# A change to a kernel

A Trainium2 kernel in raw Bass for eight cores. Each change is traced through the code before it is run; then its result is given, and at the end why.

## The inputs

From the reference program:

~~~python
D_MODEL = 1024
BATCH = 8
SEQ = 2048
DEPTH = 1
MEM_TOKENS = 256
MLSTM_WIDTH = D_MODEL
MLSTM_HEADS = 4
MLSTM_HEAD_DIM = MLSTM_WIDTH // MLSTM_HEADS
MLSTM_CONV = 4
MLSTM_QKV_BLOCK = 4
MLSTM_CHUNK = 64
MOBA_WIDTH = D_MODEL // 2
MOBA_HEADS = 4
MOBA_HEAD_DIM = MOBA_WIDTH // MOBA_HEADS
MOBA_BLOCK = 256
MOBA_TOP_K = 3
MOBA_QUERY_GROUP = 32
MEM_WIDTH = D_MODEL // 2
MEM_HEADS = 4
MEM_HEAD_DIM = MEM_WIDTH // MEM_HEADS
MIX_WIDTH = MLSTM_WIDTH + MOBA_WIDTH + MEM_WIDTH
IN_SPLITS = (MLSTM_WIDTH, MLSTM_WIDTH, MOBA_WIDTH, MOBA_WIDTH, MOBA_WIDTH, MOBA_WIDTH, MEM_WIDTH, MEM_WIDTH)
IN_WIDTH = 2 * MLSTM_WIDTH + 4 * MOBA_WIDTH + 2 * MEM_WIDTH
ROPE_THETA = 10000.0
DEEPNORM_ALPHA = (2 * DEPTH) ** 0.25
DEEPNORM_BETA = (8 * DEPTH) ** -0.25
LN_EPS = 1e-5
def setup_inputs(seed: int = 0) -> dict:
    key = jax.random.key(seed)
    ks = jax.random.split(key, 20)
    f32 = jnp.float32
    nrm = lambda k, shp: jax.random.normal(k, shp, dtype=f32)
    x = nrm(ks[0], (BATCH, SEQ, D_MODEL))
    mem = nrm(ks[1], (BATCH, MEM_TOKENS, D_MODEL))
    positions = jnp.broadcast_to(jnp.arange(SEQ, dtype=jnp.int32)[None, :], (BATCH, SEQ))
    w_in = nrm(ks[2], (D_MODEL, IN_WIDTH)) * D_MODEL ** -0.5
    mlstm_conv_w = nrm(ks[3], (MLSTM_CONV, MLSTM_WIDTH)) * MLSTM_CONV ** -0.5
    mlstm_conv_b = 0.01 * nrm(ks[4], (MLSTM_WIDTH,))
    nblk = MLSTM_WIDTH // MLSTM_QKV_BLOCK
    bshape = (nblk, MLSTM_QKV_BLOCK, MLSTM_QKV_BLOCK)
    mlstm_wq = nrm(ks[5], bshape) * MLSTM_QKV_BLOCK ** -0.5
    mlstm_wk = nrm(ks[6], bshape) * MLSTM_QKV_BLOCK ** -0.5
    mlstm_wv = nrm(ks[7], bshape) * MLSTM_QKV_BLOCK ** -0.5
    mlstm_w_gates = nrm(ks[8], (3 * MLSTM_WIDTH, 2 * MLSTM_HEADS)) * (3 * MLSTM_WIDTH) ** -0.5
    b_i = 0.1 * nrm(ks[9], (MLSTM_HEADS,))
    b_f = jnp.linspace(3.0, 6.0, MLSTM_HEADS, dtype=f32) + 0.01 * nrm(ks[10], (MLSTM_HEADS,))
    mlstm_b_gates = jnp.concatenate([b_i, b_f])
    mlstm_norm_g = 1.0 + 0.02 * nrm(ks[11], (MLSTM_WIDTH,))
    mlstm_skip = 1.0 + 0.02 * nrm(ks[12], (MLSTM_WIDTH,))
    w_mem_kv = nrm(ks[13], (D_MODEL, 2 * MEM_WIDTH)) * D_MODEL ** -0.5
    w_out = nrm(ks[14], (MIX_WIDTH, D_MODEL)) * MIX_WIDTH ** -0.5 * DEEPNORM_BETA
    ln_g = 1.0 + 0.02 * nrm(ks[15], (D_MODEL,))
    ln_b = 0.02 * nrm(ks[16], (D_MODEL,))
    return {'x': x, 'mem': mem, 'positions': positions, 'w_in': w_in,
            'mlstm_conv_w': mlstm_conv_w, 'mlstm_conv_b': mlstm_conv_b,
            'mlstm_wq': mlstm_wq, 'mlstm_wk': mlstm_wk, 'mlstm_wv': mlstm_wv,
            'mlstm_w_gates': mlstm_w_gates, 'mlstm_b_gates': mlstm_b_gates,
            'mlstm_norm_g': mlstm_norm_g, 'mlstm_skip': mlstm_skip,
            'w_mem_kv': w_mem_kv, 'w_out': w_out, 'ln_g': ln_g, 'ln_b': ln_b}
~~~

## The kernel

This version passes the check below. Parts that the changes do not touch are left out, as marked.

~~~python
import numpy as np
from contextlib import ExitStack
import concourse.bass as bass
import concourse.mybir as mybir
from concourse.bass_utils import run_bass_kernel_spmd
F32 = mybir.dt.float32
BF16 = mybir.dt.bfloat16
I32 = mybir.dt.int32
AF = mybir.ActivationFunctionType
ALU = mybir.AluOpType
AX = mybir.AxisListType
P = 128
# ... lines 13 to 27 left out
    def inc(self, *label):
        self.n += 1
        if self.first:
            assert label not in self.at, (self.name, label)
            self.at[label] = self.n * self.step
        assert self.at[label] == self.n * self.step, (self.name, label)
        return self.sem, self.step
# ... lines 35 to 53 left out
    def is_full(self, key):
        return self.full[self.of[key]], self.nth[key]
    def is_free(self, key):
        return self.free[self.of[key]], self.nth[key]
# ... lines 58 to 65 left out
    def wait_ge(self, sem, value):
        if self.seen.get(sem.name, 0) < value:
            self.eng.wait_ge(sem, value)
            self.seen[sem.name] = value
# ... lines 70 to 75 left out
    for c, it in main:
# ... lines 77 to 83 left out
def make_plan():
    MM = 0.2147
    plan = []
    wl = [("xm", 0, 0), ("xm", 1, 0), ("k", 0, 0), ("v", 0, 0)]
    for j in range(4):
        wl += [("zm", 0, j), ("zm", 1, j)]
        if j < 3:
            wl += [("xm", 0, j + 1), ("xm", 1, j + 1), ("k", 0, j + 1), ("v", 0, j + 1)]
    wl += [("km", 0, 0), ("vm", 0, 0), ("q", 0, 0), ("qc", 0, 0)]
    for T in range(4):
        wl += [("za", 0, T), ("zc", 0, T)] + ([("q", 0, T + 1), ("qc", 0, T + 1)] if T < 3 else [])
    last = {"xm": 8, "zm": 8, "vm": 2}
    def tile(kind, c, j):
        n = 2 * MM * (0.5 if kind == "km" else 1.0)
        ev = [(n, ("pj", kind, c, j, s)) for s in range(4)]
        if c % 4 == min(4, last.get(kind, 4)) - 1:
            g = wl.index((kind, c // 4, j))
            if g + 3 < len(wl):
                ev.append((0, ("ldw", g + 3)))
# ... lines 103 to 107 left out
    def xm_conv(j):
        ev = [(0, ("halo", j))] if j else []
        for c in range(9):
            if c < 8:
                ev += tile("xm", c, j)
# ... lines 113 to 124 left out
        for kind, c in (("v", 0), ("k", 1), ("v", 1)):
# ... lines 126 to 131 left out
    plan += [e for _, e in [(0, ("trv", 0, k)) for k in range(4)] + xm_conv(0) + [(0, ("tra", 0)), (0, ("G",))] + gates(0)]
    N = [(i, h) for i in range(16) for h in range(4)]
    for j in range(4):
        main = []
        for n in range(16):
# ... lines 137 to 149 left out
            if j:
                if n == 1:
                    main.append((0, ("st1", j - 1)))
                if 2 <= n < 6:
                    main.append((0, ("hn", j - 1, n - 2)))
# ... lines 155 to 157 left out
                if 3 <= n < 7:
                    main.append((0.5, ("tr", j - 1, n - 3)))
# ... lines 160 to 162 left out
        for c in range(8):
            fill += tile("zm", c, j)
            if j < 3 and c % 2 == 1:
                fill.append((0, ("trv", j + 1, c // 2)))
        fill.append((0, ("ldx", j + 2)))
        if j < 3:
            fill += xm_conv(j + 1) + [(0, ("tra", j + 1))] + gates(j + 1)
        else:
            fill += tiles("km", 0) + tiles("vm", 0) + tiles("q", 0) + tiles("qc", 0)
# ... lines 172 to 181 left out
    for idx, it in enumerate(items):
# ... lines 183 to 193 left out
    for T in range(4):
        plan += [e for _, e in tiles("za", T) + tiles("zc", T)] + [("ldx", 4 + T + 2)] * (T < 2)
# ... lines 196 to 198 left out
        if T == 0:
            main += [(0, ("st1", 3)), (0, ("st2", 3)), (0, ("hn", 3, 0))]
            extra = [[(0.5, ("tr", 3, h))] + ([(0, ("hn", 3, h + 1))] if h < 3 else []) for h in range(4)]
            extra[3] += [(0, ("spill", 3)), (0, ("ldln",)), (0, ("ldwo",)), (0, ("kmb",)), (0, ("ldcat", 0))]
# ... lines 203 to 238 left out
                        o2.append(sel[k // step])
                o = o2
            fill += o
        if T < 3:
            fill += tiles("qc", T + 1)
        plan += weave(main, fill)
    plan.append(("ldr",))
    for i in range(12, 16):
        plan += [e for _, e in osl(i)]
    plan.append(("ln2", 15))
    return plan, wl, items, heads
def build_nc(counts):
    nc = bass.Bass("TRN2", target_bir_lowering=False)
    def din(name, shape, dt=F32):
        return nc.dram_tensor(name, list(shape), dt, kind="ExternalInput").ap()
    xT_d = din("xT", [DM, NT])
    x_d = din("x", [NT, DM])
    memT_d = din("memT", [DM, 256])
    pos_d = din("pos", [1, NT], I32)
    w_in_d = din("w_in", [DM, INW])
    w_kv_d = din("w_kv", [DM, 1024])
    w_out_d = din("w_out", [2048, DM])
    convw_d = din("convw", [P, 8, 4])
    convb_d = din("convb", [P, 8])
    wq_d = din("wq_bd", [P, 8, P])
    wk_d = din("wk_bd", [P, 8, P])
    wv_d = din("wv_bd", [P, 8, P])
    wg_d = din("wg", [P, 24, 8])
    wqT_d = din("wqT_bd", [P, 8, P])
    wkT_d = din("wkT_bd", [P, 8, P])
    wvT_d = din("wvT_bd", [P, 8, P])
    bg_d = din("bg", [1, 8])
    ng_d = din("normg", [P, 8])
    sk_d = din("skip", [P, 8])
    lng_d = din("ln_g", [1, DM])
    lnb_d = din("ln_b", [1, DM])
    invf_d = din("invf", [P, 1])
# ... lines 276 to 281 stand in the diff
    xT_v = xT_d.rearrange("(kc p) t -> p kc t", p=P)
    memT_v = memT_d.rearrange("(kc p) t -> p kc t", p=P)
    PLAN, WL, ITEMS, HEADS = make_plan()
    W_COL = {"xm": 0, "zm": 1024, "q": 2048, "k": 2560, "v": 3072, "za": 3584, "qc": 4096, "zc": 4608}
    with ExitStack() as es:
        ARENA_BYTES = 206 * 1024 - 4800
        arena = es.enter_context(nc.sbuf_tensor("arena", [P, ARENA_BYTES // 2], BF16))
        ps = [es.enter_context(nc.psum_tensor("ps%d" % k, [P, 512], F32)) for k in range(8)]
        def view(off, shape, dt=BF16):
            esz = 2 if dt == BF16 else 4
            n = 1
            for s_ in shape[1:]:
                n *= s_
            nbytes = n * esz
            assert off % 4 == 0 and off + nbytes <= ARENA_BYTES, (off, nbytes)
            ap = arena[0:shape[0], off // 2: (off + nbytes) // 2]
            if dt != BF16:
                ap = ap.bitcast(dt)
            if len(shape) == 3:
                ap = ap.rearrange("p (a b) -> p a b", a=shape[1])
            elif len(shape) == 4:
                ap = ap.rearrange("p (a b c) -> p a b c", a=shape[1], b=shape[2])
            return ap
        def sb(name, shape, dt):
            return es.enter_context(nc.sbuf_tensor(name, shape, dt))
        ident = sb("ident", [P, P], BF16)
        onesb = sb("onesb", [P, P], BF16)
        ones32 = sb("ones32", [P, P], F32)
        U32 = sb("U32", [P, P], F32)
        triT = sb("triT", [P, P], BF16)
        triAB = sb("triAB", [P, 512], BF16)
        esel = sb("esel", [8, 8, P], BF16)
        one1 = sb("one1", [P, 1], F32)
        eps1 = sb("eps1", [P, 1], F32)
        bgrow = sb("bg_s", [P, 8], F32)
        invf = sb("invf_s", [P, 1], F32)
        convw = sb("convw_s", [P, 8, 4], F32)
# ... lines 319 to 326 left out
        WR = [view(32768 + 8192 * s_, [P, 8, 512]) for s_ in range(3)]
        X = [view(57344 + 8192 * s_, [P, 8, 512]) for s_ in range(2)]
# ... lines 329 to 348 left out
        SM = view(188720, [P, 2, P])
        WQB, WKB, WVB = [view(189232 + 2048 * s_, [P, 8, P]) for s_ in range(3)]
        DIAG = view(195376, [P, 8, 4, P])
        o = 203568
        GB = view(o, [P, 8, 16])
        WX = [view(o + 256 + 256 * s_, [P, 64], F32) for s_ in range(2)]
        GT = view(o + 768, [P, 64], F32)
        GI = view(o + 1024, [P, 4, 8], F32)
        LF = view(o + 1152, [P, 16], F32)
        ST6 = view(o + 1216, [P, 16, 6], F32)
        MV = [view(o + 1600 + 128 * s_, [P, 16, 2], F32) for s_ in range(2)]
        V2, RSTD, NMR = [view(o + 1856 + 64 * s_, [P, 16], F32) for s_ in range(3)]
        MEMT = view(83968, [P, 8, 256])
        KMT = view(88064, [P, 4, 256])
        VM = view(90112, [P, 2, 512])
        QA = [view(100448, [P, 4, 512]), view(92208, [P, 4, 512])]
        QC = view(104544, [P, 4, 512])
        WO = view(108640, [P, 16, 1024])
        XROW = [view(141408, [P, DM], F32), view(145504, [P, DM], F32), view(0, [P, DM], F32), view(4096, [P, DM], F32)]
        LNG, LNB = view(96304, [P, DM], F32), view(149600, [P, DM], F32)
        T2 = view(192816, [P, 2, 512], F32)
        GSB = view(157872, [P, 16, 8], F32)
        TOP8 = view(158384, [P, 16, 8], F32)
        SELB = view(158896, [P, 16, 8])
        ST4 = view(159152, [P, 2, 12], F32)
        MV4 = view(159248, [P, 2, 2], F32)
        SC4 = view(159264, [P, 2, 4], F32)
        CATHI = view(159920, [P, 2, 8 * 512])
        CATHI = [CATHI[:, s_, :].rearrange("p (c t) -> p c t", c=8) for s_ in range(2)]
        E = view(176304, [P, 4, 512])
        ESUM = view(180400, [P, 2, 512], F32)
        RDEN = view(184496, [P, 2, 512], F32)
        OSB = view(188720, [P, 2, 512], F32)
        CATA = [view(196912, [P, 8, 512])] * 3 + [view(73728, [P, 8, 512])]
        SELT = [view(83968, [8, 4, 512]), view(153776, [8, 4, 512])]
        def sig(name, step=1):
            return Sig(nc, es, counts, name, step)
# ... lines 386 to 391 stand in the diff
        d_bd, d_bdT = sig("d_bd", 16), sig("d_bdT", 16)
        d_mem, d_wo, d_ln = sig("d_mem", 16), sig("d_wo", 16), sig("d_ln", 16)
        d_cats, d_catl = sig("d_cats", 16), [sig("d_catl%d" % k, 16) for k in range(2)]
        d_xr = [sig("d_xr%d" % k, 16) for k in range(4)]
        d_y = [sig("d_y%d" % k, 16) for k in range(4)]
        consts, pads, dw = sig("consts"), sig("pads"), sig("dw")
        trig_v, trig_a = sig("trig_v"), sig("trig_a")
        rot = sig("rot")
        halo = sig("halo")
        glog, gvec, wx = sig("glog"), sig("gvec"), sig("wx")
        cbf, skipx = sig("cbf"), sig("skipx")
        st, stat_v, stat_a = sig("st"), sig("stat_v"), sig("stat_a")
        hn, tgd, outm = sig("hn"), sig("tgd"), sig("outm")
        km, top, gscore = sig("km"), sig("top"), sig("gscore")
        pv, esum = sig("pv"), sig("esum")
        rdn, gated = sig("rdn"), sig("gated")
        lnv, lna = sig("lnv"), sig("lna")
# ... lines 409 to 414 stand in the diff
        def xslot(kind, j):
            n = j if kind in ("xm", "zm", "k", "v") else 4 + j
            return n, n % 2
        def by_act(kind, c):
            return c % 4 != 3 if kind == "xm" else kind in ("qc", "v", "vm") or (kind == "km" and c % 2 == 1)
        def item_head(idx):
            kind, T, h = ITEMS[idx][0:3]
            return 8 * T + h + (0 if kind == "m" else 4)
        def by_pe(g):
            return g % 8 < 4 or g < 8
        def row_slot(i):
            return i % 2 if i < 14 else i - 12
        def tot_slot(i, h):
            return (4 * i + h) % 20
        def uses(ev):
            kind, a = ev[0], ev[1:]
            if kind == "pj":
                return [a[0:3]] if a[3] == 0 else [], [a[0:3]] if a[3] == 3 else []
            if kind == "gate":
                return [("gate", a[0])] if a[1] == 0 else [], [("gate", a[0])] if a[1] == 3 else []
            if kind == "O":
                return [ev[0:3]] if a[2] == 0 else [], [ev[0:3]] if a[2] == 3 else []
            if kind == "D":
                both = [ev + (0,), ev + (1,)]
                return both, both
            if kind == "sc":
                return [("s", a[0])], [("s", a[0])]
            if kind == "pv":
                g = item_head(a[0])
                own = [("o", g)] + ([("den", g)] if by_pe(g) else [])
                return own if a[0] == HEADS[g][0] else [], own if a[0] == HEADS[g][-1] else []
            if kind == "den":
                return ([], []) if by_pe(a[0]) else ([ev], [ev])
            if kind in ("conv", "G", "cum", "U", "S", "num", "tr", "sg", "sT"):
                return [ev], [ev]
            return [], []
        BANK, ended, going = {}, [-8 + b for b in range(8)], set()
        for n, ev in enumerate(PLAN):
            begins, ends = uses(ev)
            for u in begins:
                BANK[u] = min((b for b in range(8) if b not in going), key=lambda b: ended[b])
                going.add(BANK[u])
            for u in ends:
                going.remove(BANK[u])
                ended[BANK[u]] = n + 0.1 * ends.index(u)
        LAST_M = {T: max(k for k, it in enumerate(ITEMS) if it[0] == "m" and it[1] == T) for T in range(4)}
        LAST_I = {T: max(k for k, it in enumerate(ITEMS) if it[1] == T) for T in range(4)}
        with nc.Block() as block:
            @block.tensor
            def _(pe):
                w = Waits(pe)
                def acquire(b, key):
                    prev = bank.turn(b, key)
                    if prev is not None:
                        w.wait_ge(*bank.is_free(prev))
                def project(kind, c, j, s):
                    key = (kind, c, j)
                    b = BANK[key]
                    g, sl = wslot(kind, c, j)
# ... lines 474 to 486 stand in the diff
                        if kind == "v":
                            mm = pe.matmul(ps[b][:], X[j % 2][:, kc, sl128[c]], WR[sl][:, kc, :], start=kc == 0, stop=kc == 7)
                        elif kind == "km":
                            mm = pe.matmul(ps[b][:, 0:256], WR[sl][:, kc, cs], MEMT[:, kc, :], start=kc == 0, stop=kc == 7)
                        elif kind == "vm":
                            mm = pe.matmul(ps[b][:], MEMT[:, kc, cs], WR[sl][:, kc, :], start=kc == 0, stop=kc == 7)
                        else:
                            mm = pe.matmul(ps[b][:], WR[sl][:, kc, cs], X[xslot(kind, j)[1]][:, kc, :], start=kc == 0, stop=kc == 7)
                    if s == 3:
                        mm.then_inc(*bank.filled(key))
                def conv(c, j):
                    b = BANK["conv", c, j]
                    w.wait_ge(*dw[c])
                    w.wait_ge(*(halo[j] if j else pads["xm"]))
                    w.wait_ge(*bank.is_free(("xm", c, j)))
                    acquire(b, ("conv", c, j))
                    for tap in range(4):
                        mm = pe.matmul(ps[b][:], DIAG[:, c, tap, :], XM[j % 2][:, c, tap:tap + 512], start=tap == 0, stop=tap == 3)
                    mm.then_inc(*bank.filled(("conv", c, j)))
                def gate_weights():
                    w.wait_ge(*d_bdT["wg"])
                    b = BANK["G",]
                    acquire(b, ("G",))
                    for c in range(8):
                        pe.matmul(ps[b][:, 16 * c:16 * c + 8], WT32[0][:, c, :], WG32[:, c, :], start=True, stop=False)
                        pe.matmul(ps[b][:, 16 * c:16 * c + 8], WT32[1][:, c, :], WG32[:, 8 + c, :], start=False, stop=True)
                        mm = pe.matmul(ps[b][:, 16 * c + 8:16 * c + 16], WT32[2][:, c, :], WG32[:, 16 + c, :], start=True, stop=True)
                    mm.then_inc(*bank.filled(("G",)))
                def gate(j, ci):
                    b = BANK["gate", j]
                    if ci == 0:
                        w.wait_ge(*bank.is_free(("G",)))
                        for c in range(8):
                            w.wait_ge(*bank.is_free(("conv", c, j)))
                        acquire(b, ("gate", j))
                    for c in range(8):
# ... lines 523 to 577 left out
                def transposes(j, h):
                    w.wait_ge(*consts["last"])
                    b = BANK["tr", j, h]
                    acquire(b, ("tr", j, h))
                    pT = ps[b][:].bitcast(BF16)
                    for ci in range(4):
                        w.wait_ge(*hn[j, h, ci])
                        for ec in range(2):
                            mm = pe.transpose(pT[:, ci * 256 + ec * P:ci * 256 + (ec + 1) * P], HN[:, ci, ec * P:(ec + 1) * P], ident[:])
                    mm.then_inc(*bank.filled(("tr", j, h)))
                def scores(idx):
# ... lines 589 to 592 left out
                    if kind == "m":
                        w.wait_ge(*bank.is_free(("km", h, 0)))
                        w.wait_ge(*bank.is_free(("qc", h, T)))
# ... lines 596 to 619 left out
                def values(idx):
# ... lines 621 to 640 left out
                            mm.then_inc(*bank.filled(("den", g)))
                    if kind == "m":
                        w.wait_ge(*bank.is_free(("vm", half, 0)))
                        mm = pe.matmul(ps[bo][:], VM[:, half, h * P:(h + 1) * P], e, start=first, stop=last)
                    elif kind == "w":
                        w.wait_ge(*bank.is_free(("v", (2 * n + half) % 4, (2 * n + half) // 4)))
                        mm = pe.matmul(ps[bo][:], VA[:, 2 * n + half, h * P:(h + 1) * P], e, start=first, stop=False)
                    else:
                        w.wait_ge(*bank.is_free(("v", 3, n // 2)))
                        for hf in range(2):
                            mm = pe.matmul(ps[bo][:, 256:512], VA[:, 2 * n + hf, h * P:(h + 1) * P], e[:, hf * 256:(hf + 1) * 256], start=False, stop=hf == 1)
                    mm.then_inc(*(bank.filled(("o", g)) if last else pv.inc(idx)))
                def denominator(g):
                    if not by_pe(g):
                        b = BANK["den", g]
                        acquire(b, ("den", g))
                        w.wait_ge(*esum[HEADS[g][-1]])
                        pe.matmul(ps[b][:], ones32[:], ESUM[:, g % 2, :], start=True, stop=True).then_inc(*bank.filled(("den", g)))
                def sel_gate(T):
                    b = BANK["sg", T]
                    acquire(b, ("sg", T))
                    w.wait_ge(*km["mean"])
                    for h in range(4):
                        w.wait_ge(*rot["q", h, T])
                        for q4 in range(4):
                            mm = pe.matmul(ps[b][:, (4 * h + q4) * 8:(4 * h + q4 + 1) * 8], QA[T % 2][:, h, sl128[q4]], kmb[:, h, :], start=True, stop=True)
                    mm.then_inc(*bank.filled(("sg", T)))
                def sel_turn(T, h):
                    b = BANK["sT", T, h]
                    acquire(b, ("sT", T, h))
                    w.wait_ge(*gscore["pen", T])
                    for q4 in range(4):
                        mm = pe.transpose(ps[b][:].bitcast(BF16)[0:8, sl128[q4]], SELB[:, 4 * h + q4, :], ident[:])
                    mm.then_inc(*bank.filled(("sT", T, h)))
                def output(i, half, s):
                    T = i // 4
# ... lines 677 to 683 stand in the diff
                        src = CATA[T][:, kc, sl128[i % 4]] if kc < 8 else CATHI[T % 2][:, kc - 8, sl128[i % 4]]
                        mm = pe.matmul(ps[b][:], src, WO[:, kc, half * 512:(half + 1) * 512], start=kc == 0, stop=kc == 15)
                    if s == 3:
                        mm.then_inc(*bank.filled(("O", i, half)))
                for ev in PLAN:
                    kind, a = ev[0], ev[1:]
                    if kind == "pj":
                        project(*a)
                    elif kind == "conv":
                        conv(*a)
                    elif kind == "G":
                        gate_weights()
                    elif kind == "gate":
                        gate(*a)
                    elif kind == "cum":
                        cumulate(*a)
                    elif kind == "U":
                        unit(*a)
                    elif kind == "S":
                        m_scores(*a)
                    elif kind == "D":
                        m_delta(*a)
                    elif kind == "num":
                        m_num(*a)
                    elif kind == "tr":
                        transposes(*a)
                    elif kind == "sc":
                        scores(*a)
                    elif kind == "pv":
                        values(*a)
                    elif kind == "den":
                        denominator(*a)
                    elif kind == "sg":
                        sel_gate(*a)
                    elif kind == "sT":
                        sel_turn(*a)
# ... lines 720 to 722 left out
            def _(act):
                w = Waits(act)
                def evacuate(kind, c, j):
                    key = (kind, c, j)
                    src = ps[BANK[key]]
                    if kind in ("zm", "za", "zc"):
                        w.wait_ge(*bank.is_full(key))
                        if kind == "zm":
                            dst = CATM[j % 2][:, c, :]
                            if j >= 2:
                                w.wait_ge(*d_cats[j - 2])
                        else:
                            dst = CATHI[j % 2][:, c + (4 if kind == "zc" else 0), :]
# ... lines 736 to 742 left out
                    elif by_act(kind, c):
                        w.wait_ge(*bank.is_full(key))
                        if kind == "xm":
# ... lines 746 to 750 left out
                        elif kind == "qc":
                            dst, src_ = QC[:, c, :], src[:]
                            if j == 0:
                                w.wait_ge(*bank.is_free(("tr", 2, 3)))
                            else:
                                w.wait_ge(*bank.is_full(("s", LAST_M[j - 1])))
                        elif kind == "km":
# ... lines 758 to 761 left out
                def conv(c, j):
                    w.wait_ge(*bank.is_full(("conv", c, j)))
                    w.wait_ge(*d_small["skip"])
                    if j >= 2:
                        w.wait_ge(*bank.is_free(("tr", j - 2, 3)))
# ... lines 767 to 816 left out
                def stat_root(j):
# ... lines 818 to 820 left out
                    if j:
                        w.wait_ge(*hn[j - 1, 3, 3])
                    act.activation(out=RSTD, in_=V2, func=AF.Exp, scale=-0.5).then_inc(*stat_a.inc("rstd", j))
                def normalise(j, h):
                    w.wait_ge(*stat_v["nmr", j])
                    prev = (j, h - 1) if h else (j - 1, 3)
                    if prev[0] >= 0:
                        w.wait_ge(*bank.is_full(("tr",) + prev))
                    for ci in range(4):
                        n = 4 * ci + h
                        act.activation(out=HN[:, ci, :], in_=TOT[:, tot_slot(4 * j + ci, h), 0:256], func=AF.Identity, scale=RSTD[:, n:n + 1], bias=NMR[:, n:n + 1]).then_inc(*hn.inc(j, h, ci))
# ... lines 832 to 856 left out
                def sel_turn(T, h):
                    w.wait_ge(*bank.is_full(("sT", T, h)))
                    if T == 2:
                        w.wait_ge(*bank.is_full(("vm", 1, 0)))
# ... lines 861 to 868 left out
                for ev in PLAN:
                    kind, a = ev[0], ev[1:]
                    if kind == "pj" and a[3] == 3:
# ... lines 872 to 874 left out
                    elif kind == "tra":
# ... lines 876 to 888 left out
                    elif kind == "hn":
# ... lines 890 to 901 left out
            def _(dve):
# ... lines 903 to 930 left out
                def evacuate(kind, c, j):
# ... lines 932 to 945 left out
                    elif kind in ("xm", "km") and not by_act(kind, c):
                        w.wait_ge(*bank.is_full(key))
                        if kind == "xm":
# ... lines 949 to 953 left out
                def carry(j):
                    for c in range(8):
                        w.wait_ge(*bank.is_free(("xm", c, j - 1)))
                    if j >= 2:
                        w.wait_ge(*bank.is_full(("conv", 7, j - 2)))
                    dve.tensor_copy(XM[j % 2][:, :, 0:3], XM[(j - 1) % 2][:, :, 512:515]).then_inc(*halo.inc(j))
# ... lines 960 to 1036 left out
                def stat_mean(j):
                    w.wait_ge(*stat_a["rstd", j])
                    if j:
                        w.wait_ge(*hn[j - 1, 3, 3])
                    dve.scalar_tensor_tensor(NMR, MV[j % 2][:, :, 0], -1.0, RSTD, ALU.mult, ALU.mult).then_inc(*stat_v.inc("nmr", j))
                def transposes(j, h):
                    pT = ps[BANK["tr", j, h]][:].bitcast(BF16).rearrange("p (ci ec t) -> p ci ec t", ci=4, ec=2)
                    w.wait_ge(*bank.is_full(("tr", j, h)))
                    w.wait_ge(*skipx[j, h, 1])
                    for ec in range(2):
# ... lines 1047 to 1052 left out
                        stt.then_inc(*(tgd.inc(j, h) if ec == 0 else bank.freed(("tr", j, h))))
                def block_sums(j):
                    for h in range(4):
                        w.wait_ge(*rot["k", h, j])
                        dve.tensor_reduce(km32[:, h, 2 * j:2 * j + 2], KA[:, h, 512 * j:512 * j + 512].rearrange("p (n k) -> p n k", n=2), AX.X, ALU.add).then_inc(*km.inc("sum", h, j))
                def block_means():
                    w.wait_ge(*km["sum", 3, 3])
                    dve.tensor_scalar(kmb[:], km32[:], 1.0 / 256.0, None, ALU.mult).then_inc(*km.inc("mean"))
# ... lines 1061 to 1079 left out
                def denominator(g):
# ... lines 1081 to 1084 left out
                    w.wait_ge(*bank.is_free(("zc", hh, T) if hh < 4 else ("za", hh - 4, T)))
# ... lines 1086 to 1133 left out
                for ev in PLAN:
# ... lines 1135 to 1137 left out
                    elif kind == "pj" and a[3] == 3:
                        evacuate(*a[0:3])
                    elif kind == "halo":
# ... lines 1141 to 1154 left out
                        m_stats(*a)
                    elif kind == "st1":
                        stat_square(*a)
                    elif kind == "st2":
                        stat_mean(*a)
                    elif kind == "tr":
                        transposes(*a)
                    elif kind == "kmr":
                        block_sums(*a)
                    elif kind == "kmb":
                        block_means()
                    elif kind == "pv":
                        values(*a)
                    elif kind == "den":
                        denominator(*a)
                    elif kind == "sg":
                        sel_gate(*a)
                    elif kind == "smax":
                        sel_max(*a)
                    elif kind == "spen":
                        sel_penalty(*a)
                    elif kind == "O" and a[2] == 3:
                        output(*a[0:2])
                    elif kind == "ln1":
                        row_stats(*a)
                    elif kind == "ln2":
                        row_scale(*a)
            @block.gpsimd
            def _(pool):
                w = Waits(pool)
                def load(s, label, dst, src):
                    pool.dma_start(out=dst, in_=src).then_inc(*s.inc(*label))
                def band(t, pattern, base, op=ALU.is_ge):
                    pool.affine_select(out=t, in_=t, pattern=pattern, compare_op=op, fill=0.0, base=base, channel_multiplier=-1).then_inc(*consts.inc(consts.n))
                def load_weights(g):
                    kind, part, j = WL[g]
# ... lines 1191 to 1196 stand in the diff
                        src = w_in_v[:, :, W_COL[kind] + 512 * part:W_COL[kind] + 512 * part + 512]
# ... lines 1198 to 1205 stand in the diff
                    load(d_pos, (j,), POS, pos_d[:, 512 * j:512 * j + 512].partition_broadcast(P))
                def rotate(kind, c, j):
                    key = (kind, c, j)
                    w.wait_ge(*bank.is_free(key))
                    if kind == "k":
                        dst = KA[:, c, 512 * j:512 * j + 512]
                    else:
                        dst = QA[j % 2][:, c, :]
                        if j == 0:
                            w.wait_ge(*bank.is_free(("tr", 2, 3)))
                        elif j == 1:
                            w.wait_ge(*bank.is_full(("U", 15, 5)))
                        else:
                            w.wait_ge(*bank.is_full(("s", LAST_I[j - 2])))
                    pool.tensor_tensor(dst, RT1, RT2, ALU.add).then_inc(*rot.inc(*key))
                def m_copy(i, h):
                    w.wait_ge(*bank.is_free(("D", i, h, 0)))
                    w.wait_ge(*bank.is_free(("D", i, h, 1)))
                    w.wait_ge(*bank.is_full(("num", i, h)))
                    pool.tensor_copy(CBF[:, h, :, 0:257], C32[:, h, :, 0:257]).then_inc(*cbf.inc(i, h))
                def gated_out(j, h):
                    for ec in range(2):
                        c = 2 * h + ec
                        w.wait_ge(*(tgd[j, h] if ec == 0 else bank.is_free(("tr", j, h))))
                        w.wait_ge(*bank.is_free(("zm", c, j)))
                        pool.tensor_tensor(CATM[j % 2][:, c, :], TG[:, ec, :], CATM[j % 2][:, c, :], ALU.mult).then_inc(*outm.inc(j, h, ec))
                load(d_x[0], ("lo",), X[0][:, 0:4, :], xT_v[:, 0:4, 0:512])
                load(d_w0[0], ("w",), WR[0][:, :, 0:P], w_in_v[:, :, 0:P])
                load(d_x[0], (0,), X[0][:, 4:8, :], xT_v[:, 4:8, 0:512])
                for c in range(1, 4):
                    load(d_w0[c], ("w",), WR[0][:, :, c * P:(c + 1) * P], w_in_v[:, :, c * P:(c + 1) * P])
                pool.memset(ident[:], 1.0).then_inc(*consts.inc("one", "ident"))
                w.wait_ge(*consts["one", "ident"])
                pool.affine_select(out=ident[:], in_=ident[:], pattern=[[1, P]], compare_op=ALU.is_equal, fill=0.0, base=0, channel_multiplier=-1).then_inc(*consts.inc("ident"))
                pool.memset(XM[0][:, :, 0:3], 0.0).then_inc(*pads.inc("xm"))
                load_weights(1)
                load_pos(0)
                load(d_bd, ("q",), WQB[:], wq_d)
                load(d_bd, ("k",), WKB[:], wk_d)
                load(d_bd, ("v",), WVB[:], wv_d)
                load_weights(2)
                load_x(1)
                for t in (onesb, ones32, one1, U32, triT, triAB, esel):
                    pool.memset(t[:], 1.0).then_inc(*consts.inc("one", t.name))
                pool.memset(eps1[:], LN_EPS).then_inc(*consts.inc("eps"))
                w.wait_ge(*consts["eps"])
                band(U32[:], [[1, P]], 0)
                band(triT[:], [[1, P]], 0)
                band(triAB[:, 0:256], [[1, 256]], 0)
                band(triAB[:, 256:512], [[1, 256]], -128)
                band(esel[:], [[1, 8], [0, P]], 0, ALU.is_equal)
                pool.memset(negm[:], 0.0).then_inc(*consts.inc("neg"))
                w.wait_ge(*consts["neg"])
                pool.tensor_scalar(triAB[:], triAB[:], -1.0, 30000.0, ALU.add, ALU.mult).then_inc(*consts.inc("tri"))
                for j in range(4, 8):
                    pool.memset(negm[:].rearrange("p h (j r c) -> p h j r c", j=4, r=2)[:, :, j - 4, :, j:8], -1e30).then_inc(*(consts.inc("last") if j == 7 else consts.inc("neg", j)))
                pool.memset(C32, 0.0).then_inc(*pads.inc("C"))
                for s_ in range(2):
# ... lines 1264 to 1273 stand in the diff
                        rotate(*a[0:3])
                    elif kind == "cb":
                        m_copy(*a)
                    elif kind == "tr":
                        gated_out(*a)
                    elif kind == "ldm":
# ... lines 1280 to 1296 stand in the diff
                def load_trig(T):
                    w.wait_ge(*d_trs[3])
                    w.wait_ge(*bank.is_free(("q", 3, T - 1) if T else ("k", 3, 3)))
                    sp.dma_start(out=TRIG, in_=trig_d[T]).then_inc(*d_trl.inc(T))
                def spill_out(j):
                    w.wait_ge(*outm[j, 3, 1])
                    sp.dma_start(out=catm_d[j], in_=CATM[j % 2]).then_inc(*d_cats.inc(j))
                def load_out(T):
                    w.wait_ge(*d_cats[T])
                    if T == 0:
                        w.wait_ge(*hn[3, 3, 3])
                    elif T < 3:
                        w.wait_ge(*bank.is_full(("O", 4 * T - 1, 1)))
                    else:
                        w.wait_ge(*rot["q", 3, 3])
                    sp.dma_start(out=CATA[T], in_=catm_d[T]).then_inc(*d_catl[T // 3].inc(T))
                def store_row(i):
                    s_ = row_slot(i)
                    w.wait_ge(*lnv["y", i])
                    sp.dma_start(out=y_d[sl128[i], :], in_=XROW[s_]).then_inc(*d_y[s_].inc(i))
                    if i + 2 < 14:
                        w.wait_ge(*d_y[s_][i])
                        load_row(i + 2)
                small = [(invf, invf_d), (convw, convw_d), (convb, convb_d), (normg, ng_d), (bgrow, bg_d.partition_broadcast(P)), (skipv, sk_d)]
                for n, (dst, src) in enumerate(small):
                    sp.dma_start(out=dst[:], in_=src).then_inc(*(d_small.inc("skip") if n == 5 else d_small.inc(n)))
                w.wait_ge(*d_w[1][1])
                for n, (dst, src) in enumerate([(WT32[0], wqT_d), (WT32[1], wkT_d), (WT32[2], wvT_d), (WG32, wg_d)]):
# ... lines 1325 to 1331 stand in the diff
                    elif kind == "spill":
                        spill_out(*a)
                    elif kind == "ldcat":
                        load_out(*a)
                    elif kind == "ldln":
                        w.wait_ge(*hn[3, 3, 3])
                        w.wait_ge(*bank.is_full(("U", 15, 5)))
                        sp.dma_start(out=LNG, in_=lng_d.partition_broadcast(P)).then_inc(*d_ln.inc("g"))
                        sp.dma_start(out=LNB, in_=lnb_d.partition_broadcast(P)).then_inc(*d_ln.inc("b"))
                        load_row(0)
                        load_row(1)
                    elif kind == "ldr":
                        w.wait_ge(*bank.is_full(("s", LAST_I[3])))
                        load_row(14)
                        load_row(15)
                    elif kind == "ln2":
                        store_row(*a)
                for i in range(12, 16):
                    w.wait_ge(*d_y[row_slot(i)][i])
    return nc
def build():
    counts = {}
    build_nc(counts)
    return build_nc(counts)
def _prep_shared(inp):
    f = np.float32
    sh = {}
    sh["w_in"] = np.ascontiguousarray(inp["w_in"], dtype=f)
    sh["w_kv"] = np.ascontiguousarray(inp["w_mem_kv"], dtype=f)
    sh["w_out"] = np.ascontiguousarray(inp["w_out"], dtype=f)
    sh["convw"] = np.ascontiguousarray(np.asarray(inp["mlstm_conv_w"], dtype=f).T.reshape(8, P, 4).transpose(1, 0, 2))
    sh["convb"] = np.ascontiguousarray(np.asarray(inp["mlstm_conv_b"], dtype=f).reshape(8, P).T)
    def bd(w):
        w = np.asarray(w, dtype=f)
        full = np.zeros((8, P, P), dtype=f)
        for g in range(256):
            c, r = divmod(g * 4, P)
# ... lines 1369 to 1413 left out
~~~

## The check

Each version is built for the chip and then run in the instruction-level simulator with its race detector on. The run must end, and the outputs must be finite and agree with the reference within bounds. A version can fail by a data race, a semaphore race, a deadlock, NaN or inf, wrong values, a read of memory that it has not written, or a refusal by the build. The simulator fills memory that was never written with NaN and refuses most reads of bytes that still belong to an earlier tile.

## Change 1, to the kernel above

~~~diff
--- before.py
+++ after.py
@@ -276,6 +276,9 @@
     y_d = nc.dram_tensor("y", [NT, DM], F32, kind="ExternalOutput").ap()
     catm_d = nc.dram_tensor("catm_s", [4, P, 8, 512], BF16, kind="Internal").ap()
     trig_d = nc.dram_tensor("trig_s", [4, P, 1024], F32, kind="Internal").ap()
+    wb_d = nc.dram_tensor("wb_s", [10, P, 8, 512], BF16, kind="Internal").ap()
+    xb_d = nc.dram_tensor("xb_s", [4, P, 8, 512], BF16, kind="Internal").ap()
+    wob_d = nc.dram_tensor("wob_s", [P, 16, 1024], BF16, kind="Internal").ap()
     w_in_v = w_in_d.rearrange("(kc p) n -> p kc n", p=P)
     w_kv_v = w_kv_d.rearrange("(kc p) n -> p kc n", p=P)
     w_out_v = w_out_d.rearrange("(kc p) n -> p kc n", p=P)
@@ -386,6 +389,11 @@
         bank = Psum(nc, es, counts)
         d_small = sig("d_small", 16)
         d_w = [sig("d_w%d" % k, 16) for k in range(3)]
+        d_wb = [sig("d_wb%d" % k, 16) for k in range(3)]
+        d_ws = [sig("d_ws%d" % k, 16) for k in range(3)]
+        d_xs = [sig("d_xs%d" % k, 16) for k in range(2)]
+        d_wos = sig("d_wos", 16)
+        d_xb = [sig("d_xb%d" % k, 16) for k in range(2)]
         d_w0 = [sig("d_w0%d" % c, 16) for c in range(4)]
         d_x = [sig("d_x%d" % k, 16) for k in range(2)]
         d_pos, d_trs, d_trl = sig("d_pos", 16), sig("d_trs", 16), sig("d_trl", 16)
@@ -409,6 +417,9 @@
         sl128 = [slice(i * P, (i + 1) * P) for i in range(16)]
         TWO_PI = 2.0 * np.pi
         LN_S = float(np.log(SC256))
+        KEPT = [("xm", 0), ("xm", 1), ("zm", 0), ("zm", 1), ("k", 0), ("v", 0), ("q", 0), ("qc", 0), ("za", 0), ("zc", 0)]
+        def first_use(g):
+            return not any(WL[k][0:2] == WL[g][0:2] for k in range(g))
         def wslot(kind, c, j):
             g = WL.index((kind, c // 4, j))
             return g, g % 3
@@ -474,13 +485,15 @@
                     if s == 0:
                         if g == 0:
                             w.wait_ge(*d_w0[c]["w"])
+                        elif first_use(g):
+                            w.wait_ge(*d_w[sl][g])
                         else:
-                            w.wait_ge(*d_w[sl][g])
+                            w.wait_ge(*d_wb[sl][g])
                         if kind in ("km", "vm"):
                             w.wait_ge(*d_mem["mem"])
                         else:
                             n, xs = xslot(kind, j)
-                            w.wait_ge(*d_x[xs][n])
+                            w.wait_ge(*(d_x if n < 4 else d_xb)[xs][n])
                         acquire(b, key)
                     cs = slice(c % 4 * P, (c % 4 + 1) * P)
                     for kc in (2 * s, 2 * s + 1):
@@ -677,7 +690,7 @@
                     b = BANK["O", i, half]
                     if s == 0:
                         acquire(b, ("O", i, half))
-                        w.wait_ge(*d_wo[3])
+                        w.wait_ge(*d_wo["w"])
                         w.wait_ge(*d_catl[T // 3][T])
                         w.wait_ge(*gated["a", 8 * T + 7])
                     for kc in range(4 * s, 4 * s + 4):
@@ -1191,6 +1204,8 @@
                     if g >= 3:
                         k0, p0, j0 = WL[g - 3]
                         w.wait_ge(*bank.is_full((k0, 1 if k0 == "vm" else 4 * p0 + 3, j0)))
+                        if first_use(g - 3) and k0 not in ("km", "vm"):
+                            w.wait_ge(*d_ws[g % 3][g - 3])
                     if kind in ("km", "vm"):
                         src = w_kv_v[:, :, 0:512] if kind == "km" else w_kv_v[:, :, 512:1024]
                     else:
@@ -1198,8 +1213,9 @@
                     load(d_w[g % 3], (g,), WR[g % 3][:], src)
                 def load_x(n):
                     if n >= 2:
-                        w.wait_ge(*bank.is_full(("zm", 7, n - 2) if n < 6 else ("zc", 3, n - 6)))
-                    load(d_x[n % 2], (n,), X[n % 2][:], xT_v[:, :, 512 * (n % 4):512 * (n % 4) + 512])
+                        w.wait_ge(*bank.is_full(("zm", 7, n - 2)))
+                        w.wait_ge(*d_xs[n % 2][n - 2])
+                    load(d_x[n % 2], (n,), X[n % 2][:], xT_v[:, :, 512 * n:512 * n + 512])
                 def load_pos(j):
                     if j:
                         w.wait_ge(*trig_v["c", j - 1])
@@ -1264,10 +1280,14 @@
                     pool.memset(VU[s_][:, :, 256:258], 1.0).then_inc(*(pads.inc("ones") if s_ else pads.inc("ones0")))
                 for ev in PLAN:
                     kind, a = ev[0], ev[1:]
-                    if kind == "ldw":
+                    if kind == "ldw" and first_use(a[0]):
                         load_weights(*a)
-                    elif kind == "ldx":
+                    elif kind == "ldx" and a[0] < 4:
                         load_x(*a)
+                    elif kind == "halo":
+                        load(d_wos, (a[0],), wob_d[:, 4 * a[0]:4 * a[0] + 4, :], w_out_v[:, 4 * a[0]:4 * a[0] + 4, :])
+                        if a[0] == 1:
+                            load(d_wos, (0,), wob_d[:, 0:4, :], w_out_v[:, 0:4, :])
                     elif kind == "tra" and a[0] < 3:
                         load_pos(a[0] + 1)
                     elif kind == "pj" and a[3] == 3 and a[0] in ("q", "k"):
@@ -1280,17 +1300,34 @@
                         w.wait_ge(*bank.is_full(("U", 11, 5)))
                         w.wait_ge(*halo[3])
                         load(d_mem, ("mem",), MEMT[:], memT_v)
-                    elif kind == "ldwo":
-                        w.wait_ge(*d_cats[3])
-                        w.wait_ge(*hn[3, 3, 3])
-                        w.wait_ge(*bank.is_free(("tr", 3, 3)))
-                        for q4 in range(4):
-                            load(d_wo, (q4,), WO[:, 4 * q4:4 * q4 + 4, :], w_out_v[:, 4 * q4:4 * q4 + 4, :])
             @block.sync
             def _(sp):
                 w = Waits(sp)
                 def load_row(i):
                     sp.dma_start(out=XROW[row_slot(i)], in_=x_d[sl128[i], :]).then_inc(*d_xr[row_slot(i)].inc(i))
+                def keep_weights(g):
+                    w.wait_ge(*(d_w0[3]["w"] if g == 0 else d_w[g % 3][g]))
+                    if g == 0:
+                        for c in range(3):
+                            w.wait_ge(*d_w0[c]["w"])
+                    sp.dma_start(out=wb_d[KEPT.index(WL[g][0:2])], in_=WR[g % 3][:]).then_inc(*d_ws[g % 3].inc(g))
+                def load_weights(g):
+                    k0, p0, j0 = WL[g - 3]
+                    w.wait_ge(*bank.is_full((k0, 1 if k0 == "vm" else 4 * p0 + 3, j0)))
+                    g0 = [k[0:2] for k in WL].index(WL[g][0:2])
+                    w.wait_ge(*d_ws[g0 % 3][g0])
+                    if first_use(g - 3) and k0 not in ("km", "vm"):
+                        w.wait_ge(*d_ws[g % 3][g - 3])
+                    sp.dma_start(out=WR[g % 3][:], in_=wb_d[KEPT.index(WL[g][0:2])]).then_inc(*d_wb[g % 3].inc(g))
+                def keep_x(n):
+                    w.wait_ge(*d_x[n % 2][n])
+                    sp.dma_start(out=xb_d[n], in_=X[n % 2][:]).then_inc(*d_xs[n % 2].inc(n))
+                def load_x(n):
+                    w.wait_ge(*bank.is_full(("zm", 7, n - 2) if n < 6 else ("zc", 3, n - 6)))
+                    w.wait_ge(*d_xs[n % 2][n - 4])
+                    if n < 6:
+                        w.wait_ge(*d_xs[n % 2][n - 2])
+                    sp.dma_start(out=X[n % 2][:], in_=xb_d[n - 4]).then_inc(*d_xb[n % 2].inc(n))
                 def spill_trig(j):
                     w.wait_ge(*trig_a["c", j])
                     sp.dma_start(out=trig_d[j], in_=TRIG).then_inc(*d_trs.inc(j))
@@ -1325,7 +1362,23 @@
                     sp.dma_start(out=dst[:], in_=src).then_inc(*(d_bdT.inc("wg") if n == 3 else d_bdT.inc(n)))
                 for ev in PLAN:
                     kind, a = ev[0], ev[1:]
-                    if kind == "tra":
+                    if kind == "pj" and a[1] % 4 == 0 and a[3] == 3:
+                        g = wslot(*a[0:3])[0]
+                        if first_use(g) and a[0] not in ("km", "vm"):
+                            keep_weights(g)
+                        if a[0] == "xm" and a[1] == 0:
+                            keep_x(a[2])
+                    elif kind == "ldw" and not first_use(a[0]):
+                        load_weights(*a)
+                    elif kind == "ldx" and a[0] >= 4:
+                        load_x(*a)
+                    elif kind == "ldwo":
+                        w.wait_ge(*d_cats[3])
+                        w.wait_ge(*hn[3, 3, 3])
+                        w.wait_ge(*bank.is_free(("tr", 3, 3)))
+                        w.wait_ge(*d_wos[3])
+                        sp.dma_start(out=WO, in_=wob_d).then_inc(*d_wo.inc("w"))
+                    elif kind == "tra":
                         spill_trig(*a)
                     elif kind == "trl":
                         load_trig(*a)
~~~

### Trace

1. The diff, hunk by hunk.
- DRAM: adds `wb_s` [10,P,8,512], `xb_s` [4,P,8,512] and `wob_s` [P,16,1024], all BF16.
- Semaphores: adds `d_wb`×3, `d_ws`×3, `d_xs`×2, `d_wos`, `d_xb`×2, which is 11.
- Helpers: `KEPT` (10 pairs) and `first_use(g)`.
- PE: `project` waits on `d_w` or `d_wb`, and on `d_x` or `d_xb`; `output` waits on `d_wo["w"]`.
- Pool: `load_weights` gains a `d_ws` wait; `load_x` is cut to n<4 with a `d_xs` wait; `ldw` runs for first uses only; `halo` issues w_out casts into `wob_d`; the `ldwo` branch goes.
- SP: gains `keep_weights`, `load_weights`, `keep_x`, `load_x` and `ldwo`.

2. Which groups are first uses? `WL` runs 0 xm0, 1 xm1, 2 k, 3 v, 4 zm0, 5 zm1 for j=0. Then 6..11 are xm0, xm1, k, v, zm0, zm1 for j=1, and so on to 23. Then come 24 km, 25 vm, 26 q, 27 qc, 28 za, 29 zc, and 30 q1, 31 qc1, 32 za1 onward. First uses are 0–5 and 24–29. Without km and vm, ten remain, and `KEPT` lists exactly those pairs, so `KEPT.index(WL[g][0:2])` always finds an entry.

3. First trips of the weight slots. Group 0 arrives in four DMAs on `d_w0[c]`. `keep_weights(0)` waits for `d_w0[3]` and then for c=0..2, so all of WR[0] has landed before it is copied. The event is `a[1] % 4 == 0 and a[3] == 3`, at xm tile 0. Could Pool overwrite WR[0] during the copy? Pool's load of g=3 waits for the last xm tile and `d_ws[0][0]`, value 16. Loads 4 and 5 wait likewise on `d_ws[1][1]` and `d_ws[2][2]`.

4. Middle trip, g=6 on SP. It waits for `is_full(("v",3,0))`, for `d_ws[0][0]` (the source copy has landed), and, as `first_use(3)` holds, for `d_ws[0][3]`, value 32. It then reads `wb_d[0]` into WR[0] and increments `d_wb[0]`. PE takes `d_wb[0][6]`. For g=9, g-3=6 is not a first use; the full wait on xm tile 3 orders the overwrite after PE's reads, and those followed `d_wb[0][6]`.

5. Changing issuers on one slot. Pool's g=24 overwrites WR[0] filled by SP's g=21. Pool waits for v tile 3 of j=3, whose matmuls waited on `d_wb[0][21]`, so the write chain is closed. Later SP's g=30 reuses slot 0 after Pool's g=27: it waits for qc tile 3, for `d_ws[2][26]` and for `d_ws[0][27]`. g=31 waits for `d_ws[1][28]`, and g=32 for `d_ws[2][29]`. Every copy is therefore waited for before its slot changes.

6. Can two increments of one `d_ws` be in flight at once? `d_ws[0]` gets groups 0, 3, 27. Copy 3 needs load 3, which waited for copy 0; load 6 waited for copy 3, and copy 27 comes long after. `d_ws[1]` (1, 4, 28) and `d_ws[2]` (2, 5, 26, 29) follow the same chain, 29's load waiting for `d_ws[2][26]`. The `d_wb` entries on one slot are separated by PE's use. The Trainium skill warns about two DMAs in flight sharing a semaphore; no partial count is waited on here.

7. X slots. `keep_x(0)` waits on `d_x[0][0]`, value 32, covering both "lo" and the second half. Pool's `load_x(2)` waits for zm 7 of j=0 and `d_xs[0][0]`; `load_x(3)` for `d_xs[1][1]`. SP's n=4 waits for zm 7 of j=2, `d_xs[0][0]` and `d_xs[0][2]`, then reads `xb_d[0]`. n=5 uses zm 7 of j=3, `d_xs[1][1]` and `d_xs[1][3]`. n=6 waits for zc 3 of T=0 and `d_xs[0][2]`, and reads `xb_d[2]`; n=7 mirrors it. PE takes `d_xb[xs][n]` for n≥4. `ldx` events give 2..5 from the j loop, then 6 and 7, so each load has an issuer.

8. w_out. `halo` occurs for j=1,2,3 (`if j`). The pieces are 4:8, then 0:4, 8:12, 12:16: all 16 chunks. `d_wos` labels come in the order 1, 0, 2, 3, so `d_wos[3]` is 64, the full sum of four DMAs; no smaller count is waited on. F32 to BF16 is a casting DMA, which the Trainium skill's DMA page restricts to the GpSimd queue, and these are on Pool. SP's copies are BF16 to BF16.

9. Moving `ldwo` from Pool to SP loses Pool's program order in front of the write of WO (bytes 108640–141408). Does a Pool access still overlap it? The listed waits `d_cats[3]`, `hn[3,3,3]` and `tr(3,3)` free are kept. `spill_out(3)` waits for `outm[3,3,1]`, the last gated output of Pool, and `d_cats[3]` follows from it. So Pool's compute accesses up to that instruction are ordered. Later Pool work such as `rotate` into QA (92208–96304, 100448–104544) lies below 108640. The map in lines 329–348 is left out, so RT1 and RT2 cannot be placed.

10. The operand of `sp.dma_start(out=WO, in_=wob_d)`: `wob_d` is the bare result of `nc.dram_tensor`, without `.ap()` and without an index, while every other such handle is indexed (`catm_d[j]`, `trig_d[T]`, `y_d[...]`). The shape [P,16,1024] and dtype match WO. Whether the builder accepts a whole handle is not shown; the Trainium skill does not say. This remains a build risk that the lines do not decide.

11. Deadlock. Every engine walks PLAN in order, so a wait on earlier events is safe. SP now feeds PE's weight and X slots too, which makes SP's older waits matter to those loads as well. `ldw` g sits after the last tile of g-3, and copies sit before it. `keep_weights(g)` needs loads that Pool issued at an earlier event. `ldln` waits for hn(3,3), placed in `extra[2]`, before `extra[3]`. `ldwo` follows `spill` in `extra[3]`. `ldr` stands after the last weave. At startup SP waits for `d_w[1][1]`, which Pool issues without waiting on SP. `load_out(3)` waits for `rot["q",3,3]`; if that event preceded the q loads for T=3, SP would block itself. The positions of `ldcat` 1–3 and `trl` are in left-out lines.

12. Space and rules: SBUF is unchanged, and 11 more semaphores are a small increase. The WO load gives 32 KiB per partition, far from 65,535 descriptors per engine. Values are the same BF16 rounding as before.

13. Weighing: no printed line gives a race, a wrong value or a cycle. The riskiest new access is SP's overwrite of a slot still being copied out, closed by `w.wait_ge(*d_ws[g % 3][g - 3])`. Remaining doubts are the bare `wob_d` operand and the unseen `ldcat` order. The forecast is that the version passes.

Verdict before the run: it passes the check (chance of passing: 75 in 100).

### Result

The version passed the check. It also gave the right result on a Trainium2 chip.

## Why change 1 passed

A near version failed with a semaphore race:

~~~text
SemaphoreRace: Pool (I-9166) waits for semaphore $123 d_ws >= 16, which can be met by SP (I-9592) (incremented it to 16) and also by SP (I-9595) (incremented it to 32): on hardware the wait may pass after either.
~~~

From that version to this one (the hunks that bear on the fault; one other is left out):

~~~diff
--- before.py
+++ after.py
@@ -391,5 +391,7 @@
         d_w = [sig("d_w%d" % k, 16) for k in range(3)]
         d_wb = [sig("d_wb%d" % k, 16) for k in range(3)]
-        d_ws, d_xs, d_wos = sig("d_ws", 16), sig("d_xs", 16), sig("d_wos", 16)
+        d_ws = [sig("d_ws%d" % k, 16) for k in range(3)]
+        d_xs = [sig("d_xs%d" % k, 16) for k in range(2)]
+        d_wos = sig("d_wos", 16)
         d_xb = [sig("d_xb%d" % k, 16) for k in range(2)]
         d_w0 = [sig("d_w0%d" % c, 16) for c in range(4)]
@@ -1204,5 +1206,5 @@
                         w.wait_ge(*bank.is_full((k0, 1 if k0 == "vm" else 4 * p0 + 3, j0)))
                         if first_use(g - 3) and k0 not in ("km", "vm"):
-                            w.wait_ge(*d_ws[k0, p0])
+                            w.wait_ge(*d_ws[g % 3][g - 3])
                     if kind in ("km", "vm"):
                         src = w_kv_v[:, :, 0:512] if kind == "km" else w_kv_v[:, :, 512:1024]
@@ -1309,18 +1311,21 @@
                         for c in range(3):
                             w.wait_ge(*d_w0[c]["w"])
-                    sp.dma_start(out=wb_d[KEPT.index(WL[g][0:2])], in_=WR[g % 3][:]).then_inc(*d_ws.inc(*WL[g][0:2]))
+                    sp.dma_start(out=wb_d[KEPT.index(WL[g][0:2])], in_=WR[g % 3][:]).then_inc(*d_ws[g % 3].inc(g))
                 def load_weights(g):
                     k0, p0, j0 = WL[g - 3]
                     w.wait_ge(*bank.is_full((k0, 1 if k0 == "vm" else 4 * p0 + 3, j0)))
-                    w.wait_ge(*d_ws[WL[g][0:2]])
+                    g0 = [k[0:2] for k in WL].index(WL[g][0:2])
+                    w.wait_ge(*d_ws[g0 % 3][g0])
                     if first_use(g - 3) and k0 not in ("km", "vm"):
-                        w.wait_ge(*d_ws[k0, p0])
+                        w.wait_ge(*d_ws[g % 3][g - 3])
                     sp.dma_start(out=WR[g % 3][:], in_=wb_d[KEPT.index(WL[g][0:2])]).then_inc(*d_wb[g % 3].inc(g))
                 def keep_x(n):
                     w.wait_ge(*d_x[n % 2][n])
-                    sp.dma_start(out=xb_d[n], in_=X[n % 2][:]).then_inc(*d_xs.inc(n))
+                    sp.dma_start(out=xb_d[n], in_=X[n % 2][:]).then_inc(*d_xs[n % 2].inc(n))
                 def load_x(n):
                     w.wait_ge(*bank.is_full(("zm", 7, n - 2) if n < 6 else ("zc", 3, n - 6)))
-                    w.wait_ge(*d_xs[3])
+                    w.wait_ge(*d_xs[n % 2][n - 4])
+                    if n < 6:
+                        w.wait_ge(*d_xs[n % 2][n - 2])
                     sp.dma_start(out=X[n % 2][:], in_=xb_d[n - 4]).then_inc(*d_xb[n % 2].inc(n))
                 def spill_trig(j):
~~~

The easiest place to break is Pool's refill of `WR[0]` with group 3 while SP's copy of group 0 to `wb_d[0]` may still be reading it. The line that holds it is `w.wait_ge(*d_ws[g % 3][g - 3])`, with `d_ws` now three semaphores.

In the near version SP's weight copies all incremented one `d_ws`. The message names Pool I-9166 waiting for 16, which I-9592 or I-9595 can meet. The message gives no groups, but the code does: 16 is the count of the first increment, group 0's copy, for which among Pool's loads only that of group 3 waits, and 32 is that of the next copy, group 1's. Nothing makes copy 1 wait for copy 0. The Trainium skill's page on DMA states the rule: engines post their +1 separately, so two DMAs in flight on one semaphore can fill a count before the first has landed.

With one semaphore per slot, `d_ws[0]` takes only groups 0, 3 and 27. Copy 3 waits on `d_w[0][3]`, a load that itself waited for copy 0. SP's load of group 6 waits for copy 3 long before copy 27 is issued. Groups 1, 4, 28 and 2, 5, 26, 29 chain likewise, so each wait has one possible set of increments.

The trace in hindsight. The forecast was right. Step 6 decided it: it listed the groups on each `d_ws` and found no two copies in flight on one semaphore, the very fault of the near version.

Step 3 is false at "waits for the last xm tile": with `4 * p0 + 3` and `p0` 0, Pool's load of group 3 waits for `("xm", 3, 0)`, while xm tiles run to 7. The conclusion stands.

Step 10 is false at "without `.ap()`": the diff makes `wob_d` with `.ap()`, as it does `wb_d` and `xb_d`, and the kernel already passes whole operands such as `wq_d`. The build risk that step 13 repeats therefore had no ground in the code.

The result settles step 11's doubt about the `ldcat` order. Step 9's RT1 and RT2 and step 11's `ldcat` and `trl` places rested on left-out lines.

To carry over. When a change adds DMA completions that are waited on at intermediate counts, list the increments of each semaphore and check, for each wait, that every increment it does not count is ordered after that wait or after the increments it counts.
